# A change to a kernel

A Trainium2 kernel in Tile. Each change is traced through the code before it is run; then its result is given, and at the end why.

## The inputs

From the reference program:

~~~python
D_MODEL = 1024
BATCH = 1
SEQ = 2048
DEPTH = 1
D_INNER = D_MODEL
HEAD_DIM = 64
N_HEADS = D_INNER // HEAD_DIM
N_MIXERS = 2
GRID_W = 64
NA_ROWS = 8
NA_COLS = 16
NA_QBLOCK = 16
NA_KBLOCK = NA_QBLOCK + NA_COLS
DIL_PAIRS = ((128, 1), (512, 4), (2048, 16))
N_DIL_GROUPS = len(DIL_PAIRS)
RMS_EPS = 1e-6
NEG_INF = -1e30
kernel_name = "hybrid_natten_dilated_encoder"
_drawn_inputs = setup_inputs
def setup_inputs(seed: int = 0) -> dict:
    key = jax.random.key(seed)
    ks = jax.random.split(key, 10)
    f32 = jnp.float32
    n_in_a = 4 * D_INNER
    n_in_b = (3 * N_DIL_GROUPS + 1) * D_INNER
    return {
        "x": jax.random.normal(ks[0], (BATCH, SEQ, D_MODEL), f32),
        "norm_0": 1.0 + 0.02 * jax.random.normal(ks[1], (D_MODEL,), f32),
        "w_in_0": jax.random.normal(ks[2], (D_MODEL, n_in_a), f32) * D_MODEL ** -0.5,
        "rpb_0": 0.02 * jax.random.normal(ks[3], (N_HEADS, 2 * NA_ROWS - 1, 2 * NA_COLS - 1), f32),
        "w_out_0": jax.random.normal(ks[4], (D_INNER, D_MODEL), f32) * D_INNER ** -0.5,
        "norm_1": 1.0 + 0.02 * jax.random.normal(ks[5], (D_MODEL,), f32),
        "w_in_1": jax.random.normal(ks[6], (D_MODEL, n_in_b), f32) * D_MODEL ** -0.5,
        "w_out_1": jax.random.normal(ks[7], (D_INNER, D_MODEL), f32) * D_INNER ** -0.5,
        "norm_f": 1.0 + 0.02 * jax.random.normal(ks[8], (D_MODEL,), f32),
    }
def setup_inputs(seed=0):
    import zlib
    import numpy as np
    out = dict(_drawn_inputs(seed))
    spreads = {}
    factors = {'norm_0': 8.0, 'rpb_0': 24.106, 'norm_f': 8.985}
    for name, (base, spread) in spreads.items():
        noise = np.random.default_rng([zlib.crc32(name.encode()), seed]).standard_normal(out[name].shape)
        drawn = base * np.exp(spread * noise) if base else spread * noise
        out[name] = __import__('jax').numpy.asarray(drawn.astype(out[name].dtype))
    for name, factor in factors.items():
        out[name] = (out[name] * factor).astype(out[name].dtype)
    return out
~~~

## The kernel

This version passes the check below. Parts that the changes do not touch are left out, as marked.

~~~python
from contextlib import ExitStack
import numpy as np
import concourse.bass as bass
import concourse.tile as tile
from concourse import mybir
from concourse._compat import with_exitstack
from concourse.masks import make_identity
F32 = mybir.dt.float32
F32R = mybir.dt.float32r
BF16 = mybir.dt.bfloat16
I32 = mybir.dt.int32
AF = mybir.ActivationFunctionType
OP = mybir.AluOpType
PSUM = bass.MemoryType.PSUM
DRAM = bass.MemoryType.DRAM
S, D, H, HD = 2048, 1024, 16, 64
# ... lines 17 to 22 left out
RES_BUFS, RES_EARLY = 3, 1
# ... lines 24 to 27 left out
TAB_N = [(k1 - k0) * 24 for _, k0, k1 in TABLES]
# ... lines 29 to 48 left out
def build(ctx, tc, x, xr, xt, wg, tab, w_out, n0, nf, out):
# ... lines 50 to 57 left out
    wod = {f: dram.tile([128, 4, 2, 512], F32, name=f"wod{f}") for f in ("T1", "T2", "T3", "T4")}
# ... lines 59 to 61 left out
    one = ctx.enter_context(tc.tile_pool(name="one", bufs=1))
    xs = pool("xs", 32)
    wp = pool("wp", 8)
    raw = pool("raw", 6)
# ... lines 66 to 69 left out
    def vh(shape, dt, nm):
        if not vhalf:
            t = vp([128, 1024], dt, nm)
            vhalf.extend((t[:, :512], t[:, 512:]))
        return vhalf.pop(0)
# ... lines 75 to 79 left out
    ep = pool("ep", 2)
# ... lines 81 to 84 left out
    more = pool("more", 2)
    ev = pool("ev", 8)
    rbp = pool("rbp", 3)
# ... lines 88 to 91 left out
    z = ev([128, 512], BF16, "z")
    nc.vector.memset(z, 0.0)
    zp = bank(512, "zp")
    for _ in range(8):
        nc.tensor.matmul(zp, z[:, :128], z, start=True, stop=True)
    ident = one.tile([128, 128], F32, name="ident")
    make_identity(nc, ident)
# ... lines 99 to 101 left out
    rt = one.tile([128, 16], F32, name="rt")
    rth = one.tile([128, 8], F32, name="rth")
    g0 = one.tile([128, NK], F32, name="g0")
    accs = [one.tile([128, 512], F32, name=f"acc{i}") for i in range(2)]
    nc.scalar.dma_start(g0, n0)
    def rsqrt(y, m, n):
# ... lines 108 to 110 left out
        nc.vector.tensor_scalar(y.bitcast(I32), h, -1, 0x5F3759DF, op0=OP.mult, op1=OP.add)
        for _ in range(3):
            nc.gpsimd.tensor_tensor(a, y, y, OP.mult)
            nc.gpsimd.tensor_tensor(a, a, m, OP.mult)
            nc.gpsimd.tensor_scalar(a, a, -0.5, 1.5, op0=OP.mult, op1=OP.add)
            nc.gpsimd.tensor_tensor(y, y, a, OP.mult)
# ... lines 117 to 120 left out
    def load_item(it):
        kind, a, b = it
        t = raws[it] = raw([128, 512], F32, "raw")
# ... lines 124 to 128 left out
    def use_item(it):
        kind, a, b = it
        state["event"] = clock[0]
        t = raws.pop(it)
        if kind == "w":
# ... lines 134 to 137 left out
            split_to(wh[b][:, :, o:o + 256], wl[b][:, :, o:o + 256], t, None)
        else:
# ... lines 140 to 142 left out
            nc.vector.tensor_tensor(l, t, h.bitcast(F32), OP.subtract)
# ... lines 144 to 150 left out
    def stats(*cs):
        n = 4 * len(cs)
        m = tiny.tile([128, 8], F32, name="m")[:, :n]
        for i, c in enumerate(cs):
            ss = rows.pop(c)
            nc.vector.tensor_tensor(m[:, 4 * i:4 * i + 4], ss[:, 0:8:2], ss[:, 1:8:2], OP.add)
        nc.vector.tensor_scalar(m, m, 1.0 / D, EPS, op0=OP.mult, op1=OP.add)
        y = rt[:, 4 * cs[0]:4 * cs[0] + n]
        rsqrt(y, m, n)
        if cs[0] < 2:
            nc.gpsimd.tensor_scalar(rth[:, 4 * cs[0]:4 * cs[0] + n], y, 0.5, 1.0, op0=OP.mult, op1=OP.mult)
    dgs = {}
# ... lines 163 to 170 stand in the diff
    def spread_rstd(c):
        p = bank(512, "prb")
        h, l = dgs.pop(c)
        nc.tensor.matmul(p, onesr, h, start=True, stop=False)
        nc.tensor.matmul(p, onesr, l, start=False, stop=True)
        rb[c] = rbp([128, 512], F32, "rb")
        if c < 2:
            nc.scalar.activation(lay("k", rb[c]), of("k", p), AF.Copy)
        else:
            nc.scalar.activation(rb[c], p, AF.Copy)
    def reorder_rstd(c):
        t = rbp([128, 512], F32, "rb")
# ... lines 183 to 198 left out
    def load_ahead():
        while state["loaded"] < min(len(items), state["used"] + AHEAD):
            load_item(items[state["loaded"]])
            state["loaded"] += 1
    def consume(n, asked=False, turn=False):
        for _ in range(n):
# ... lines 205 to 214 left out
    def need(it):
        while it in items[state["used"]:]:
# ... lines 217 to 224 left out
    def store(key, lag, f):
        n = len(later)
        while n and later[n - 1][0] > clock[0] + lag:
            n -= 1
        later.insert(n, (clock[0] + lag, key, f))
    def due(n):
        clock[0] += n
        while later and later[0][0] <= clock[0]:
            later.pop(0)[2]()
    written = set()
    def must(*keys):
        assert all(k in written for k in keys), keys
        for n in range(len(later) - 1, -1, -1):
            if later[n][1] in keys:
                for _ in range(n + 1):
                    later.pop(0)[2]()
                break
    def evac(kind, hp, c, p, then):
        tmp = ev([128, 512], F32, "tmp")
        nc.vector.tensor_tensor(lay(kind, tmp), of(kind, p), lay(kind, rb[c]), OP.mult)
        then.append(lambda: give(kind, hp, c, tmp))
    def give(kind, hp, c, t, bank_=False):
        while sum(e[1][0] in "kqg" for e in later) > 1:
            later.pop(0)[2]()
        s = slice(c * 512, c * 512 + 512)
        written.add((kind, hp, c))
        to, at = (lambda o: lay(kind, o), of(kind, t)) if bank_ else (lambda o: o, t)
        if kind == "g":
            sg = ev([128, 512], F32, "sg")
            nc.scalar.activation(to(sg), at, AF.Tanh, scale=0.5)
            nc.vector.scalar_tensor_tensor(to(sg), to(sg), 1.0, at, op0=OP.add, op1=OP.mult)
            store(("g", hp, c), 12, lambda: nc.sync.dma_start(sgd[hp][:, s], sg))
            return
        if bank_:
            t = ev([128, 512], F32, kind)
            nc.scalar.activation(to(t), at, AF.Copy)
        store((kind, hp, c), 12, lambda: nc.sync.dma_start((qd if kind == "q" else kd)[hp][:, s], t))
    def evac_v(u, t, p):
        v = ev([128, 512], F32, "v")
        nc.scalar.activation(v, p, AF.Copy, scale=rth[:, t:t + 1] if t < 8 else 0.5)
        dst = vd[u].rearrange("h n d -> n h d")[t * 128:t * 128 + 128]
        written.add(("v", u, t))
        store(("v", u, t), 8, lambda: nc.sync.dma_start(dst, v.rearrange("p (h d) -> p h d", h=4)))
    order7 = (1, 6, 2, 7, 5, 4, 3)
# ... lines 269 to 281 stand in the diff
        def form(n, P):
            src = A[n, uses[P][0]]
            F[n, P] = t = wp([128, 2, 512], F32R, "f")
            split_to(t[:, 0], t[:, 1], src, HD ** -0.5 if us[n][0] == "q" else None)
        def sum_(n, f):
            a, b, o = {"S1": ("A21", "A22", OP.add), "S2": ("S1", "A11", OP.subtract),
                       "S3": ("A11", "A21", OP.subtract), "S4": ("A12", "S2", OP.subtract)}[f]
            A[n, f] = xp([128, 512], F32, "s") if f in ("S1", "S2") else A[n, {"S3": "A21", "S4": "A12"}[f]]
            nc.vector.tensor_tensor(A[n, f], A[n, a], A[n, b], o)
        def product(n, P):
# ... lines 292 to 295 left out
            x, t = X1[uses[P][1]], F.pop((n, P))
# ... lines 297 to 303 left out
        def keep(n):
            kind = us[n][0]
            U[n, 1] = ep([128, 512], F32, "p1")
            nc.scalar.activation(lay(kind, U[n, 1]), of(kind, B[n, 1]), AF.Copy)
        def add(n, i, P):
            kind = us[n][0]
            U[n, i] = xp([128, 512], F32, "u")
            nc.vector.tensor_tensor(lay(kind, U[n, i]), of(kind, B[n, P]), lay(kind, U[n, 1]), OP.add)
        def out_(n, a, c, P, u, then):
            kind, j = us[n]
            tmp = ev([128, 512], F32, "tmp")
            nc.vector.tensor_tensor(lay(kind, tmp), of(kind, B[n, P]), lay(kind, u), OP.add)
# ... lines 316 to 334 stand in the diff
                product(n, P)
                kind, j = us[n]
                now, then = then, []
                if P == 1:
                    keep(n)
                elif P == 6:
                    add(n, "2", 6)
                elif P == 2:
                    if c0 == 0:
                        evac(kind, 2 * j, c0, B[n, 2], then)
                    else:
                        then.append(lambda kind=kind, j=j, p=B[n, 2]: give(kind, 2 * j, c0, p, True))
                elif P == 7:
                    add(n, "3", 7)
                elif P == 5:
                    out_(n, 1, c0 + 1, 5, U[n, "3"], then)
                elif P == 4:
                    out_(n, 1, c0, 4, U[n, 1], then)
                elif P == 3:
                    out_(n, 0, c0 + 1, 3, U[n, "2"], then)
                for f in now:
                    f()
                ahead(i)
                also(n - last, i - 7 * n)
            for f in then:
                f()
        return ahead, run
# ... lines 362 to 364 left out
    def load_x(c0, f, k, to, cols=slice(0, 512)):
        r, c = int(f[1]) - 1, int(f[2]) - 1 + c0
        nc.sync.dma_start(to[:, cols], xt[(4 * r + k) * 128:(4 * r + k + 1) * 128, c * 512 + cols.start:c * 512 + cols.stop])
    def normed(f, c, k, t):
        nc.vector.scalar_tensor_tensor(t, t, gain(f, k), rb[c], op0=OP.mult, op1=OP.mult)
    def split_to(h, l, t, scale):
        if scale is None:
            nc.scalar.activation(h, t, AF.Copy)
            nc.vector.tensor_tensor(l, t, h.bitcast(F32), OP.subtract)
        else:
            nc.scalar.activation(h, t, AF.Copy, scale=scale)
            nc.vector.scalar_tensor_tensor(l, t, scale, h.bitcast(F32), op0=OP.mult, op1=OP.subtract)
    VR, W = {}, {}
    def load_v0(u, a, b, t=None, cols=slice(0, 512), by=nc.sync):
        key = u, a, b
        if key not in VR:
            VR[key] = t or raw([128, 512], F32, "raw")
        o = 512 * b
        by.dma_start(VR[key][:, cols], wg[KINDS["v"] + 2 * u + a, :, o + cols.start:o + cols.stop])
    def split_v(u, a, b, ks=(0, 1), by=None, fresh=True):
        t = VR[u, a, b].rearrange("p (k c) -> p k c", c=256)
        if ks[0] == 0 and (a == 0 if by is None else a == 1) and fresh:
# ... lines 387 to 389 left out
        if by is None:
            nc.scalar.activation(h, t[:, k], AF.Copy)
        else:
            by.tensor_copy(h, t[:, k])
        nc.vector.tensor_tensor(l, t[:, k], h.bitcast(F32), OP.subtract)
# ... lines 395 to 398 left out
    def values_of(X1, u, ts, ks):
        for t in ts:
            if ks[0] == 0:
                ps[t] = bank(512, "pv")
        for k in ks:
            x = X1["B%d%d" % (k // 4 + 1, ts[0] // 4 % 2 + 1)][k % 4]
            h, l = W[u, k // 2][0][:, k % 2], W[u, k // 2][1][:, k % 2]
            for m, (a, b) in enumerate(((x[0], h), (x[0], l), (x[1], h))):
                for t in ts:
# ... lines 408 to 417 left out
    def weights_ahead(k, i):
        b = RW.setdefault(k, {})
        if i == 0:
            t = mkp([128, 3, 512], F32, "raww")
            b.update(zip(("B11", "B12", "B21", "B22"), [t[:, j] for j in range(3)] + [lp([128, 512], F32, "raww")]))
# ... lines 423 to 425 left out
        if 3 <= i <= 6:
            to, x_, y_, o = (("B22", "B22", "B12", OP.subtract), ("B12", "B12", "B11", OP.subtract),
                             ("B11", "B11", "B22", OP.add), ("B21", "B21", "B11", OP.subtract))[i - 3]
            nc.vector.tensor_tensor(b[to], b[x_], b[y_], o)
        if 7 <= i <= 10:
            f, t = (("T2", b["B11"]), ("T3", b["B22"]), ("T1", b["B12"]), ("T4", b["B21"]))[i - 7]
            h, l = ev([128, 512], F32R, "wh"), t.bitcast(F32R)
            split_to(h, l, t, None)
            for m, v in enumerate((h, l)):
                written.add(("wo", k, f, m))
                store(("wo", k, f, m), 6, lambda m=m, v=v: nc.sync.dma_start(wod[f][:, k, m], v.bitcast(F32)))
    X2 = {}
    L2 = {}
    more_rows = {}
    def stage_one():
# ... lines 441 to 447 stand in the diff
              for f in ("B11", "B21", "B22")}
        spot = mkp([128, 3, 512], F32, "spot")
        land = {f: [p([128, 512], F32, "land") for _ in range(4)] for f, p in (("x22", xp), ("x11", vh))}
        land["x12"] = fours(kp, 2, F32)
# ... lines 452 to 458 stand in the diff
        def split(f, t, k, scale=None):
            if f == "T4":
                X1.setdefault(f, []).append((xs([128, 512], F32R, "h"), xs([128, 512], F32R, "l")))
            elif f[0] == "T":
                X1.setdefault(f, []).append((next(slots), next(slots)))
            split_to(*X1[f][k], t, -1.0 if f == "T3" else scale and gain(scale, k))
        rows_in = {}
        def load_rows(*hs):
            for t, j in hs:
                rows_in[t, j] = row_at.pop(0)
                nc.sync.dma_start(rows_in[t, j], xr[t * 128:t * 128 + 128, 512 * j:512 * j + 512])
        def square_rows(*hs):
# ... lines 471 to 478 stand in the diff
            if m < 8 and i == 2:
                more_rows[m] = xp([128, 512], F32, "row"), xp([128, 512], F32, "row")
                for j in range(2):
                    nc.sync.dma_start(more_rows[m][j], xr[(8 + m) * 128:(9 + m) * 128, 512 * j:512 * j + 512])
            if m < 8 and i == 6:
                for j, t in enumerate(more_rows.pop(m)):
                    square(8 + m, j, t)
                if m in (3, 7):
                    stats(2 + m // 4)
            if (n, i) == (-3, 1):
                diagonal(2)
            if (n, i) == (-3, 3):
                spread_rstd(2)
            if (n, i) == (-3, 5):
                spot2 = mkp([128, 3, 512], F32, "spot")
                L2["x11"] = [spot2[:, k] for k in range(3)] + [lp([128, 512], F32, "land")]
                for k in range(4):
                    load_x(2, "x11", k, L2["x11"][k])
            if (n, i) == (-2, 2):
                L2["x21"] = [xp([128, 512], F32, "land") for _ in range(4)]
                for k in range(4):
                    load_x(2, "x21", k, L2["x21"][k])
# ... lines 501 to 503 left out
            if (n, i) == (-3, 4):
                diagonal(3)
            if n == 0:
                if i == 0:
                    for a, b in ((0, 0), (1, 0), (0, 1)):
                        load_v0(0, a, b)
                    X2["B11"] = [(xs([128, 512], F32R, "h"), xs([128, 512], F32R, "l")) for _ in range(4)]
                    for k in (0, 1):
                        split_to(*X2["B11"][k], L2["x11"][k], None)
                elif i == 1:
                    for a, b in ((1, 1), (0, 2), (1, 2)):
                        load_v0(0, a, b)
                    for k in (2, 3):
                        split_to(*X2["B11"][k], L2["x11"][k], None)
                    split_v(0, 0, 0)
                    split_v(0, 1, 0)
                elif i == 2:
                    X2["B21"] = [(xs([128, 512], F32R, "h"), xs([128, 512], F32R, "l")) for _ in range(4)]
                    split_v(0, 0, 1)
                elif i == 3:
                    split_v(0, 1, 1)
                    L2["x12"] = [vh([128, 512], F32, "land") for _ in range(4)]
                    for k in range(4):
                        load_x(2, "x12", k, L2["x12"][k])
                    for a in range(2):
                        load_v0(0, a, 3)
                elif i in (4, 5):
                    for k in (0, 1) if i == 4 else (2, 3):
                        split_to(*X2["B21"][k], L2["x21"][k], None)
                    if i == 5:
                        split_v(0, 0, 2)
# ... lines 535 to 541 stand in the diff
        nc.scalar.activation(onesr, ones, AF.Copy)
        load_v0(0, 1, 0, cols=parts_[0])
        load_x(0, "x11", 0, land["x11"][0], parts_[1])
        load_v0(0, 0, 0, cols=parts_[1])
        load_v0(0, 1, 0, cols=parts_[1])
        load("x11", 1)
        for b in (1, 2, 3):
# ... lines 549 to 555 left out
        for b in range(2):
            for a in range(2):
                load_v0(1, a, b)
                load_v0(1, a, b + 2)
                load("x12", 2 * b + a)
        for k in range(4):
            load("x22", k)
        halves_of = lambda c: [(4 * c + t, j) for t in range(4) for j in range(2)]
        U = {}
        blocks = {"A11": (0, 0), "A12": (0, 2), "A21": (1, 0), "A22": (1, 2)}
        places_v = {"S1": "A21", "S2": "A11", "S3": "A21", "S4": "A21"}
        WV_ = {}
# ... lines 568 to 570 left out
        def sum_v(f, *qs):
            x, y, o = {"S1": ("A21", "A22", OP.add), "S2": ("A21", "A11", OP.subtract),
                       "S3": ("A22", "A11", OP.subtract), "S4": ("A12", "A11", OP.subtract)}[f]
            for a, b in qs:
                nc.vector.tensor_tensor(raw_v(places_v[f], a, b), raw_v(x, a, b), raw_v(y, a, b), o)
        def form_v(f, b, as_=(0, 1)):
            if as_[0] == 0:
                WV_[f, b] = wp([128, 2, 512], F32R, "wh"), wp([128, 2, 512], F32R, "wl")
# ... lines 579 to 585 stand in the diff
        step = [0]
        def products_v(P, ts, ks):
            f = uses[P][0]
            for t in ts:
                if P == bank_of[P] and ks[0] == 0:
                    B[P, t] = bank(512, "pv")
                for k in ks:
                    x = X1[uses[P][1]][k]
                    h, l = (w[:, k % 2] for w in WV_[f, k // 2])
                    for m, (a, b) in enumerate(((x[0], h), (x[0], l), (x[1], h))):
                        while plan and plan[0][0] <= step[0]:
                            plan.pop(0)[1]()
                        nc.tensor.matmul(B[bank_of[P], t], a[:, t * 128:t * 128 + 128], b,
                                         start=P == bank_of[P] and k == 0 and m == 0, stop=k == 3 and m == 2,
                                         skip_group_check=True)
                        due(1)
                        step[0] += 1
        def send_v(u, t, v):
# ... lines 604 to 610 stand in the diff
            U[1, t] = xp([128, 512], F32, "u")
            nc.scalar.activation(U[1, t], B[1, t], AF.Copy)
        def add_v(to, P, t, x, made=None):
            U[to, t] = made or U[x, t]
            nc.vector.tensor_tensor(U[to, t], B[bank_of[P], t], U[x, t], OP.add)
        def t1(*ks):
            for k in ks:
                nc.vector.tensor_tensor(land["x12"][k], land["x12"][k], land["x11"][k], OP.subtract)
        def y1(*ks):
            for k in ks:
                T2[k] = ev([128, 512], F32, "y")
                nc.scalar.activation(T2[k], land["x12"][k], AF.Copy, scale=gain("x11", k))
        def less(to, x, *ks):
            for k in ks:
# ... lines 625 to 631 stand in the diff
                split(f, T2[k] if f == "T2" else land[x[:3]][k], k, x if f[0] == "B" else "x11" if f == "T1" else None)
        qs = [(a, b) for b in range(2) for a in range(2)]
        def at(n, f, *a):
            plan.append((n, lambda: f(*a)))
            plan.sort(key=lambda e: e[0])
        def copy_v(t):
            C11[t] = ev([128, 512], F32, "v")
# ... lines 639 to 702 stand in the diff
                for h in range(2):
                    for a in ((1, 0) if h == 0 else ()):
                        t = raw_v("A11", a, 0).rearrange("p (k c) -> p k c", c=256)
                        s = slice(a * 256, a * 256 + 256)
                        hi, lo = (w[:, :1, s] for w in WV_["A11", 0])
                        if a:
                            nc.vector.tensor_copy(hi, t[:, :1])
                        else:
                            split_to(*(t_[:, parts_[h]] for t_ in X1["B11"][0]), land["x11"][0][:, parts_[h]], gain("x11", 0))
                            nc.scalar.activation(hi, t[:, :1], AF.Copy)
                        nc.vector.tensor_tensor(lo, t[:, :1], hi.bitcast(F32), OP.subtract)
                    if h:
                        split_to(*(t_[:, parts_[h]] for t_ in X1["B11"][0]), land["x11"][0][:, parts_[h]], gain("x11", 0))
                    products_v(1, (2 * h, 2 * h + 1), (0,))
                continue
            for a in range(2):
                t = raw_v("A11", a, 0).rearrange("p (k c) -> p k c", c=256)
                s = slice(a * 256, a * 256 + 256)
                split_to(*(w[:, 1:, s] for w in WV_["A11", 0]), t[:, 1:], None)
            cut("B11", "x11", 1)
            products_v(1, range(4), (1,))
        products_v(1, range(4), (2, 3))
        products_v(2, range(4), (0, 1))
        products_v(2, range(4), (2, 3))
        for P in (5, 6, 7, 4, 3):
            products_v(P, range(4), (0,))
            products_v(P, range(4), (1,))
            products_v(P, range(4), (2, 3))
# ... lines 731 to 736 stand in the diff
        x22 = [xp([128, 512], F32, "land") for _ in range(4)]
        sixth = sixths()
        for k in range(4):
            load_x(2, "x22", k, x22[k])
        slots = {"T2": places_of([(emp, 4)] + [(kp, 2)] * 2),
                 "T3": places_of([(sp, 1)] * 2 + sixth),
                 "T4": places_of([(vh, 1)] * 4 + [(emp, 4)])}
        def also(n, i):
            if then:
                then.pop(0)()
            if -10 <= n < -2:
                weights_ahead(*divmod(7 * (n + 10) + i, 14))
            if (n, i) == (-1, 5):
                again = mkp([128, 3, 512], F32, "again")
                L2["x12"] = [again[:, k] for k in range(3)] + [lp([128, 512], F32, "again")]
                for k in range(4):
                    load_x(2, "x12", k, L2["x12"][k])
            if n == 0:
                if i == 0:
# ... lines 756 to 758 left out
                    for k in range(4):
                        normed("x12", 3, k, L2["x12"][k])
                if i in (1, 2, 3):
                    consume(1)
                if i == 4:
                    consume(1)
                    X2["B12"] = [(xs([128, 512], F32R, "h"), xs([128, 512], F32R, "l")) for _ in range(4)]
                if i in (4, 5):
                    for k in (0, 1) if i == 4 else (2, 3):
                        split_to(*X2["B12"][k], L2["x12"][k], None)
                if i in (5, 6):
                    consume(2)
        ahead, run = seven_products(units_two, 2, X2, also)
        def pair(u, ts, *do):
            for b in range(4):
                values_of(X2, u, ts, (2 * b, 2 * b + 1))
                if b < len(do):
                    do[b]()
        def both(*fs):
            return lambda: [f() for f in fs]
        def block(f, x, *ks):
            def g():
                if f not in X2:
                    X2[f] = [(xs([128, 512], F32R, "h"), xs([128, 512], F32R, "l")) for _ in range(4)]
                for k in ks:
                    normed(f, 3, k, x[k])
                    split_to(*X2[f][k], x[k], None)
# ... lines 786 to 790 left out
        def v(u, *ts):
            return lambda: [evac_v(u, t, ps[t]) for t in ts]
        def t123(*ks):
            def g():
                for k in ks:
                    a, b, c = x11[k], x12[k], x22[k]
                    e = nc.gpsimd if k == 3 else nc.vector
                    e.tensor_tensor(c, c, b, OP.subtract)
                    e.tensor_tensor(b, b, a, OP.subtract)
                    e.tensor_tensor(a, a, c, OP.add)
            return g
        def t4(*ks):
            def g():
                for k in ks:
                    nc.gpsimd.tensor_tensor(x21[k], x21[k], x11[k], OP.subtract)
            return g
        def form(f, x, *ks):
            def g():
                for k in ks:
                    h, l = next(slots[f]), next(slots[f])
                    X2.setdefault(f, []).append((h, l))
                    split_to(h, l, x[k], None)
            return g
        def t1(*ks):
            def g():
                for k in ks:
                    split_to(*X2["B12"][k], x12[k], None)
                X2["T1"] = X2["B12"]
            return g
# ... lines 820 to 829 stand in the diff
        for k in range(NK):
            for c in (2, 3):
                hh[k, c], hl[k, c] = X2["B%d%d" % (k // 4 + 1, c - 1)][k % 4]
    def values_left():
        for t in range(8, 16):
            c, o = t // 4, slice(t % 4 * 128, t % 4 * 128 + 128)
            p = bank(512, "pv")
# ... lines 837 to 840 left out
            for k in range(NK):
                if t >= 13 and ready["loaded"] < 2 and og_ready(ready["loaded"]):
# ... lines 843 to 848 left out
                for m, (x_, w_) in enumerate(((hh[k, c], h), (hh[k, c], l), (hl[k, c], h))):
# ... lines 850 to 920 left out
    def scores(i, between=None):
# ... lines 922 to 924 left out
        for C in cs:
# ... lines 926 to 929 left out
            for h, b in enumerate(FOURS[C % 2]):
# ... lines 931 to 937 left out
            got.append((C, pst))
        ST[i] = st = tiny.tile([128, 12], F32, name="st")
        for j, (C, pst) in enumerate(got):
# ... lines 941 to 951 left out
    def normalise(i):
        st = ST.pop(i)
        nc.vector.reciprocal(st[:, 8:12], st[:, 4:8])
        for j, C in enumerate(pairs[i][2]):
            for s in range(2):
# ... lines 957 to 959 left out
                else:
                    nc.gpsimd.tensor_scalar(X[i, C][s], X[i, C][s], st[:, o:o + 1], 1.0, op0=OP.mult, op1=OP.mult)
    def turns(m):
# ... lines 963 to 966 left out
        for j in range(3):
# ... lines 968 to 970 left out
            for s in range(2):
                for C in range(4):
                    for h in range(2):
# ... lines 974 to 976 left out
                        nc.tensor.transpose(to_, XF[2 * m + C // 2, C][s][q, j * k:j * k + k], ident[q, q])
# ... lines 978 to 981 left out
    def values(m):
# ... lines 983 to 985 left out
        vt = VT.pop((p, T))
        t = PT.pop(m).rearrange("p (s b q) -> p s b q", s=2, q=64)
        for C in range(4):
            X.pop((2 * m + C // 2, C))
            XF.pop((2 * m + C // 2, C))
# ... lines 991 to 997 left out
        og = ev([128, 512], F32, "og")
        nc.vector.tensor_tensor(og, o, SG.pop((p, T)), OP.mult)
# ... lines 1000 to 1003 left out
        def direct():
# ... lines 1005 to 1007 left out
            nc.vector.tensor_tensor(l, og[:, :256], h.bitcast(F32), OP.subtract)
# ... lines 1009 to 1012 left out
    def late_loads():
        for j in range(2):
            nc.sync.dma_start(accs[j], bass.AP(tensor=nf.tensor, offset=nf.offset + 512 * j,
                                               ap=[[0, 128], [1, 512]]))
            store(("nf", j), 40, lambda j=j: nc.scalar.activation(accs[j], accs[j], AF.Copy, scale=(0.5 * D) ** 0.5))
        late["nf"] = accs
    RES, G, Y = {}, {}, {}
    tiles = S // 256
# ... lines 1021 to 1028 left out
    def load_og(n):
        T, i = divmod(n, 4)
        must(*[("og", p, T) for p in range(NP) if slot(T, p) < parts(n)])
        if n == 1:
            G[n] = [ep([128, 4, 128], F32, "ograw") for _ in range(2)]
            for j, t in enumerate(G[n]):
# ... lines 1035 to 1040 left out
    def load_res(n, j):
        RES[n, j] = rbp([128, 512], F32, "xr")
        nc.sync.dma_start(RES[n, j], x[n * 128:n * 128 + 128, 512 * j:512 * j + 512])
    def split_og(n):
# ... lines 1045 to 1047 left out
        for j in range(2):
# ... lines 1049 to 1051 left out
            nc.vector.tensor_tensor(l[:, s], r, h[:, s].bitcast(F32), OP.subtract)
        G[n] = [(h[:, i], l[:, i]) for i in range(parts(n))]
        if parts(n) < NK:
            q = slice(n % 4 * 128, n % 4 * 128 + 128)
            G[n].append((LAST[n // 4][0][:, q], LAST[n // 4][1][:, q]))
    squared = [0]
    def add_rows(n, j, ps):
        xr = RES.pop((n, j))
# ... lines 1060 to 1062 left out
        y, st = (raw if j else ev)([128, 512], F32, "y"), Y[n][1]
        Y[n][0].append(y)
# ... lines 1065 to 1069 left out
    def finish(n):
# ... lines 1071 to 1076 left out
        def scale():
            for j in range(2):
                nc.vector.scalar_tensor_tensor(y[j], y[j], r, late["nf"][j], op0=OP.mult, op1=OP.mult)
# ... lines 1080 to 1086 left out
        else:
            roots.append((clock[0] + 8, n, root, scale, send))
    roots = []
    ended = [False]
    def run_roots():
        while roots and (roots[0][0] <= clock[0] or ended[0]):
            _, n, root, scale, send = roots.pop(0)
# ... lines 1094 to 1098 left out
    for k, (n, j) in enumerate(turns_):
        place.setdefault(n, k)
    ready = dict(loaded=0, split=0, res=RES_EARLY)
    late["loaded_at"] = {}
    def more_og():
        n = ready["loaded"]
        load_og(n)
        late["loaded_at"][n] = now()
        ready["loaded"] += 1
    def split_first(n):
        if ready["split"] == n < ready["loaded"] and whole(n):
            split_og(n)
            ready["split"] += 1
    split_run = [-1]
    def split_rows():
        n = ready["split"]
        if n < ready["loaded"] and "turn" in ready and place[n] <= ready["turn"] + (1 if split_run[0] == runs[0] else 3) and now() - late["loaded_at"][n] >= 40 and whole(n) \
                and sum(1 if len(g) == 2 else 2 for g in G.values()) <= 6:
            split_og(n)
            ready["split"] += 1
            split_run[0] = runs[0]
            return True
    def outputs():
        loaded_at = late["loaded_at"]
        def more_rows():
            load_res(*turns_[ready["res"]])
            ready["res"] += 1
        def ahead(k, i=0):
            n = ready["loaded"]
            if n < tiles and place[n] <= k + 4 and og_ready(n):
                more_og()
            if ready["res"] < min(squared[0] + RES_BUFS, k + 3, len(turns_)):
                more_rows()
            n = ready["split"]
            ready["turn"] = k
            if ended[0] and n < ready["loaded"] and place[n] <= k + 2 and now() - loaded_at[n] >= 28 and whole(n):
                split_og(n)
                ready["split"] += 1
        for k, (n, j) in enumerate(turns_):
            while n >= ready["loaded"]:
                ahead(k)
                if n >= ready["loaded"]:
                    yield None
            while n >= ready["split"]:
                while not whole(ready["split"]):
                    yield None
                split_og(ready["split"])
                ready["split"] += 1
            p = bank(512, "po")
            who = {slot(n // 4, q): q for q in range(NP)}
            for i in range(NK):
                gh, gl = G[n][i]
                q = who[i]
                while (q, j) not in woh:
# ... lines 1153 to 1161 left out
                ahead(k, i)
            while k >= ready["res"]:
# ... lines 1164 to 1169 left out
    def get4():
        return free4.pop(0) if free4 else wp([128, 1024], F32, "t4")
    def get2():
        if not free2 or grow and fed[0] >= 576:
            return grow.pop(0)([128, 512], F32, "t2")
        return free2.pop(0)
    WO = {}
    A, F, B, U, R, STF = {}, {}, {}, {}, {}, {}
# ... lines 1178 to 1183 left out
    def load_a(n, t=None):
# ... lines 1185 to 1188 left out
        A[n, "a"] = t.rearrange("p s c -> p (s c)")
        A[n, "A11"], A[n, "A12"] = (t[:, 4 * j:4 * j + 4].rearrange("p s c -> p (s c)") for j in range(2))
    def load_b(n, ts):
        T, i = 2 + n // 2, 2 * n % 4 + 1
        must(*[("og", p, T) for p in range(NP)])
        for j, t in enumerate(ts):
            A[n, "A2%d" % (j + 1)] = t
            nc.sync.dma_start(t.rearrange("p (s c) -> p s c", c=128), ogd[T][:, i, 4 * j:4 * j + 4])
    def row(n, a):
        return (8 + 2 * n + a) * 128
    def load_r(n, a, c):
        R[n, a, c] = t = get2()
        nc.sync.dma_start(t, x[row(n, a):row(n, a) + 128, 512 * c:512 * c + 512])
    def sum_a(n, f):
        a, b, o = {"S1": ("A21", "A22", OP.add), "S2": ("S1", "A11", OP.subtract),
                   "S3": ("A11", "A21", OP.subtract), "S4": ("A12", "S2", OP.subtract)}[f]
        A[n, f] = get2() if f in ("S1", "S2") else A[n, {"S3": "A21", "S4": "A12"}[f]]
        nc.vector.tensor_tensor(A[n, f], A[n, a], A[n, b], o)
    def form_a(n, P):
        F[n, P] = t = freer.pop(0) if freer else wp([128, 2, 512], F32R, "f")
        a = A[n, uses[P][0]]
        nc.scalar.activation(t[:, 0], a, AF.Copy)
        def low():
            nc.vector.tensor_tensor(t[:, 1], a, t[:, 0].bitcast(F32), OP.subtract)
            for v in {3: ("a",), 6: ("S2",), 5: ("S1",), 7: ("A21",), 4: ("A22",)}.get(P, ()):
# ... lines 1214 to 1216 left out
        if P in (1, 6, 5):
# ... lines 1218 to 1279 left out
    def evac_o(n, P):
# ... lines 1281 to 1296 left out
        elif P == 7:
# ... lines 1298 to 1301 left out
            waits.pop(n, lambda: None)()
# ... lines 1303 to 1346 left out
        def at(t, f, *a):
            store(("tail",), t, lambda: f(*a))
# ... lines 1349 to 1368 left out
        for n, P in order_t:
# ... lines 1370 to 1462 left out
def kernel(**inputs):
# ... lines 1464 to 1482 left out
    args = [nc.dram_tensor(f"in_{n}_dram", a.shape, mybir.dt.from_np(a.dtype), kind="ExternalInput").ap()
            for n, a in arrays.items()]
    args.append(nc.dram_tensor("out_0_dram", (S, D), F32, kind="ExternalOutput").ap())
# ... lines 1486 to 1490 left out
~~~

## The check

Each version is built for the chip and then run in the instruction-level simulator with its race detector on. The run must end, and the outputs must be finite and agree with the reference within bounds. A version can fail by a data race, a semaphore race, a deadlock, NaN or inf, wrong values, a read of memory that it has not written, or a refusal by the build. The simulator fills memory that was never written with NaN and refuses most reads of bytes that still belong to an earlier tile. Tile gives a tile its slot at its first write; tiles of one tag take their slots in the order in which the code first writes them, while other ready work may be reordered; a deadlock over slots is found when the kernel is built.

## Change 1, to the kernel above

~~~diff
--- before.py
+++ after.py
@@ -163,8 +163,8 @@
     def diagonal(c):
         dg = ev([128, 512], F32, "dg")
         for i in range(4):
-            nc.vector.tensor_scalar(dg[:, i * 128:(i + 1) * 128], ident, rt[:, 4 * c + i:4 * c + i + 1], None,
-                                    op0=OP.mult)
+            nc.gpsimd.tensor_scalar(dg[:, i * 128:(i + 1) * 128], ident, rt[:, 4 * c + i:4 * c + i + 1], 1.0,
+                                    op0=OP.mult, op1=OP.mult)
         dgs[c] = h, l = ev([128, 512], F32R, "dgh"), ev([128, 512], F32R, "dgl")
         nc.scalar.activation(h, dg, AF.Copy)
         nc.vector.tensor_tensor(l, dg, h.bitcast(F32), OP.subtract)
@@ -269,13 +269,13 @@
     uses = {1: ("A11", "B11"), 2: ("A12", "B21"), 3: ("S4", "B22"), 4: ("A22", "T4"),
             5: ("S1", "T1"), 6: ("S2", "T2"), 7: ("S3", "T3")}
     quarter = {"A11": 0, "A12": 1, "A21": 2, "A22": 3}
-    def seven_products(us, c0, X1, also):
+    def seven_products(us, c0, X1, also, lead=lambda i: 6, homes={}):
         seq = [(n, P) for n in range(len(us)) for P in order7]
         last = len(us) - 1
         A, F, B, U = {}, {}, {}, {}
-        made = [0]
+        made, sums = [0], []
         def load_w(n, f):
-            A[n, f] = raw([128, 512], F32, "raw")
+            A[n, f] = homes.get((n, f)) or raw([128, 512], F32, "raw")
             k, j = us[n]
             b = 512 * quarter[f]
             nc.sync.dma_start(A[n, f], wg[KINDS[k] + j, :, b:b + 512])
@@ -316,19 +316,21 @@
             if c0 == 0:
                 nc.gpsimd.tensor_tensor(tmp, tmp, rb[c], OP.mult)
             then.append(lambda: give(kind, 2 * j + a, c, tmp))
-        def ahead(i, lead=6):
+        def ahead(i, more=0):
             n, j = divmod(i, 7)
             if j == 5 and n + 2 <= last:
                 for f in ("A21", "A22", "A11"):
                     load_w(n + 2, f)
             if j == 0 and n + 1 <= last:
                 load_w(n + 1, "A12")
-            while made[0] < len(seq) and made[0] <= i + lead:
+            while made[0] < len(seq) and made[0] <= i + lead(i) + more:
                 form(*seq[made[0]])
                 made[0] += 1
             f = {0: "S1", 1: "S2", 2: "S3", 4: "S4"}.get(j)
             if f and n + 1 <= last:
-                sum_(n + 1, f)
+                sums.append((n + 1, f))
+            if sums and (sums[0][1] != "S4" or made[0] > 7 * sums[0][0] + 2):
+                sum_(*sums.pop(0))
         def run():
             then = []
             for i, (n, P) in enumerate(seq):
@@ -441,7 +443,7 @@
         us = [("k", j) for j in range(4)] + [(k, j) for j in range(4) for k in "qg"]
         for u, a, b in ((0, a, b) for b in range(4) for a in range(2)):
             VR[u, a, b] = xs([128, 512], F32, "raw")
-        for a, b in ((a, b) for b in range(3) for a in range(2)):
+        for a, b in ((a, b) for b in (2, 0, 1) for a in range(2)):
             VR[1, a, b] = raw([128, 512], F32, "raw")
         VR[1, 0, 3], VR[1, 1, 3] = accs
         X1 = {f: [(xs([128, 512], F32R, "h"), xs([128, 512], F32R, "l")) for _ in range(4)]
@@ -452,7 +454,7 @@
         land["x12"] += fours(kp, 2, F32)
         sixth = sixths()
         land["x21"] = [spot[:, k] for k in range(3)] + [lp([128, 512], F32, "land")]
-        row_at = [rbp([128, 512], F32, "row") for _ in range(3)]
+        row_at = [rbp([128, 512], F32, "row") for _ in range(2)]
         slots = places_of([(sp, 1)] * 2 + sixth + [(emp, 4)] * 2 + [(kp, 2)] * 2 + [(vh, 1)] * 2 + [(qp, 1)] * 2)
         def load(f, k):
             load_x(0, f, k, land[f][k])
@@ -471,8 +473,11 @@
             for t, j in hs:
                 row_at.append(rows_in.pop((t, j)))
                 square(t, j, row_at[-1])
+        begun = []
         def also(n, i):
             m = n + len(us) - 1
+            if begun:
+                begun.pop(0)()
             if (m, i) == (4, 0):
                 reorder_rstd(0)
                 reorder_rstd(1)
@@ -535,7 +540,8 @@
                         split_v(0, 1, 2)
         norms = {(-2, 3): ("x11", 0), (-2, 5): ("x11", 1), (-1, 0): ("x11", 2), (-1, 1): ("x11", 3),
                  (-1, 3): ("x21", 0), (-1, 4): ("x21", 1), (-1, 5): ("x21", 2), (-1, 6): ("x21", 3)}
-        ahead, run = seven_products(us, 0, X1, also)
+        ahead, run = seven_products(us, 0, X1, also, lambda i: min(3 + max(i, 0) // 2, 6),
+                                    {(0, "A11"): accs[0], (0, "A12"): accs[1]})
         parts_ = slice(0, 256), slice(256, 512)
         load_v0(0, 0, 0, cols=parts_[0], by=nc.scalar)
         load_x(0, "x11", 0, land["x11"][0], parts_[0])
@@ -579,7 +585,12 @@
             for a in as_:
                 t = raw_v(places_v.get(f, f), a, b).rearrange("p (k c) -> p k c", c=256)
                 s = slice(a * 256, a * 256 + 256)
-                split_to(WV_[f, b][0][:, :, s], WV_[f, b][1][:, :, s], t, None)
+                h, l = WV_[f, b][0][:, :, s], WV_[f, b][1][:, :, s]
+                if (f, b, a) == ("A12", 0, 1):
+                    nc.vector.tensor_copy(h, t)
+                    nc.vector.tensor_tensor(l, t, h.bitcast(F32), OP.subtract)
+                else:
+                    split_to(h, l, t, None)
         bank_of = {1: 1, 2: 1, 3: 5, 6: 6, 7: 6, 4: 6, 5: 5}
         B = {}
         plan = []
@@ -604,7 +615,10 @@
             dst = vd[u].rearrange("h n d -> n h d")[t * 128:t * 128 + 128]
             written.add(("v", u, t))
             store(("v", u, t), 8, lambda: nc.sync.dma_start(dst, v.rearrange("p (h d) -> p h d", h=4)))
-        def scaled(u, t, v):
+        def add_u3(t):
+            add_v(3, 7, t, 1, ev([128, 512], F32, "u3"))
+        def scaled(u, t, of_, i):
+            v = of_[i]
             nc.scalar.activation(v, v, AF.Copy, scale=rth[:, t:t + 1])
             send_v(u, t, v)
         def keep_v(t):
@@ -625,7 +639,7 @@
                 t = land[x][k]
                 nc.vector.scalar_tensor_tensor(T2[k] if to == "T2" else t, t, gain(x, k), T2[k], op0=OP.mult, op1=OP.subtract)
         T2 = {}
-        spare = [ep([128, 512], F32, "u") for _ in range(2)] + [more([128, 512], F32, "u") for _ in range(2)]
+        spare = [p([128, 512], F32, "u") for p in (ep, more, more, rbp)]
         C11 = {}
         def cut(f, x, *ks):
             for k in ks:
@@ -639,64 +653,83 @@
             nc.scalar.activation(C11[t], B[1, t], AF.Copy)
         def one_row(h):
             load_rows(h)
+        jobs = []
+        def job(ready, due_, ops, f, *a):
+            jobs.append((ready, due_, len(jobs), ops, f, a))
         at(12, form_v, "A11", 1)
         at(13, cut, "B11", "x11", 2, 3)
         for k in range(4):
-            at(14 + 6 * k, cut, "B21", "x21", k)
+            at((16, 22, 40, 46)[k], cut, "B21", "x21", k)
         for b in range(2):
-            at(20 + 12 * b, form_v, "A12", b)
+            at(21 + 21 * b, form_v, "A12", b)
         for t in range(4):
             at(31 + 6 * t, keep_v, t)
             at(79 + 6 * t, copy_v, t)
-        for i, q in enumerate(qs):
-            at(46 + 4 * i, sum_v, "S1", q)
-            at(50 + 6 * i, t1, i)
-            at(66 + 8 * i, cut, "T1", "x12", i)
-            at(80 + 4 * i, sum_v, "S2", q)
-            at(60 + 8 * i, y1, i)
-            at(98 + 4 * i, less, "T2", "x22", i)
-            at(114 + 8 * i, cut, "T2", None, i)
-            at(150 + 4 * i, less, "T3", "x11", i)
-            at(140 + 4 * i, sum_v, "S3", q)
-            at(166 + 6 * i, cut, "T3", "x11_", i)
-            at(206 + 3 * i, sum_v, "S4", q)
-            at(184 + 4 * i, less, "T4", "x21", i)
-            at(200 + 6 * i, cut, "T4", "x21_", i)
-            at(258 + 5 * i, cut, "B22", "x22", i)
-        for b in range(2):
-            at(62 + 10 * b, form_v, "S1", b)
-            at(112 + 8 * b, form_v, "S2", b)
-            at(156 + 10 * b, form_v, "S3", b)
-            at(216 + 9 * b, form_v, "A22", b)
-            at(256 + 9 * b, form_v, "S4", b)
+        by = (0, 12, 24, 27)
+        for P, f, x, src, ready in ((5, "T1", t1, "x12", 46), (6, "T2", less, "x22", 84), (7, "T3", less, "x11", 130),
+                                    (4, "T4", less, "x21", 130)):
+            start = {5: 96, 6: 144, 7: 192, 4: 240}[P] - 12
+            for k in range(4):
+                d = start + by[k]
+                if f == "T1":
+                    job(ready, d - 5, 1, t1, k)
+                    job(ready, d, 1, cut, f, src, k)
+                    job(ready, d + 1, 0, y1, k)
+                else:
+                    job(ready, d - 5, 1, less, f, src, k)
+                    job(ready, d, 1, cut, f, src, k)
+        for P, f, start in ((5, "S1", 84), (6, "S2", 132), (7, "S3", 180), (4, "A22", 228), (3, "S4", 276)):
+            for b in range(2):
+                d = start + 24 * b
+                if f != "A22":
+                    job(46, d - 9, 1, sum_v, f, (0, b))
+                    job(46, d - 6, 1, sum_v, f, (1, b))
+                job(46, d, 2, form_v, f, b)
+        for k in range(4):
+            job(46, 276 + by[k], 1, cut, "B22", "x22", k)
         for t in range(4):
-            at(175 + 6 * t, lambda t=t: add_v(2, 6, t, 1, spare[t]))
-            at(223 + 6 * t, lambda t=t: add_v(3, 7, t, 1, ev([128, 512], F32, "u3")))
-            at(225 + 6 * t, lambda t=t: add_v(3, 5, t, 3))
-            at(271 + 6 * t, lambda t=t: add_v(1, 4, t, 1))
-            at(319 + 6 * t, lambda t=t: add_v(2, 3, t, 2))
-            at(266 + 4 * t, lambda t=t: scaled(0, t, C11[t]))
-            at(276 + 10 * t, lambda t=t: scaled(1, t, U[1, t]))
-            at(280 + 4 * t, lambda t=t: scaled(1, 4 + t, U[3, t]))
-            at(321 + 6 * t, lambda t=t: scaled(0, 4 + t, U[2, t]))
+            job(175 + 6 * t, 160 + 6 * t, 1, add_v, 2, 6, t, 1, spare[t])
+            job(223 + 6 * t, 200 + 6 * t, 1, add_u3, t)
+            job(225 + 6 * t, 280 + 3 * t, 1, add_v, 3, 5, t, 3)
+            job(271 + 6 * t, 310 + 8 * t, 1, add_v, 1, 4, t, 1)
+            job(303 + 2 * t, 290 + 2 * t, 0, scaled, 0, t, C11, t)
+            job(301 + 2 * t, 290 + 2 * t, 0, scaled, 1, 4 + t, U, (3, t))
+            job(290 + 4 * t, 334 + t, 0, scaled, 1, t, U, (1, t))
         hs = halves_of(0) + halves_of(1)
         for i, h in enumerate(hs):
-            at(100 + 8 * i, load_rows, h)
-            at(122 + 8 * i, square_rows, h)
-        at(262, stats, 0, 1)
-        at(276, ahead, -9, -1)
-        at(280, ahead, -8, -1)
-        at(284, diagonal, 0)
-        at(290, ahead, -7, -1)
-        at(294, ahead, -6, -1)
-        at(298, diagonal, 1)
-        at(302, ahead, -5)
-        at(306, lambda: spread_rstd(0))
-        at(310, ahead, -4)
-        at(317, lambda: spread_rstd(1))
-        at(318, ahead, -3)
-        at(324, ahead, -2)
-        at(331, ahead, -1)
+            at(96 + 9 * i, load_rows, h)
+            at(113 + 9 * i, square_rows, h)
+        job(255, 255, .3, stats, 0, 1)
+        at(250, ahead, -9)
+        job(314, 303, 0.7, diagonal, 0)
+        job(323, 312, 0.7, diagonal, 1)
+        job(280, 284, 0, ahead, -8)
+        job(282, 304, 1, ahead, -7)
+        job(286, 308, 1, ahead, -6)
+        job(292, 322, 1, ahead, -5)
+        job(300, 326, 2, ahead, -3)
+        job(314, 328, 1, ahead, -2)
+        job(320, 334, 1, ahead, -1)
+        cursor = 60
+        made_at = {}
+        def made_for(e):
+            f, a = e[4:]
+            if f is cut:
+                return made_at.get((a[0], a[-1]), 0)
+            if f is form_v:
+                return max(made_at.get((a[0], (q, a[1])), 0) for q in (0, 1))
+            return 0
+        while jobs:
+            ready = [e for e in jobs if max(e[0], made_for(e)) <= cursor]
+            if not ready:
+                cursor = min(max(e[0], made_for(e)) for e in jobs)
+                continue
+            e = min(ready, key=lambda e: e[1:3])
+            jobs.remove(e)
+            at(cursor, e[4], *e[5])
+            cursor += 2.8 * e[3]
+            if e[4] in (less, t1, sum_v):
+                made_at["T1" if e[4] is t1 else e[5][0], e[5][-1]] = cursor + 3
         for k in range(2):
             if k == 0:
                 WV_["A11", 0] = wp([128, 2, 512], F32R, "wh"), wp([128, 2, 512], F32R, "wl")
@@ -731,6 +764,9 @@
         while plan:
             plan.pop(0)[1]()
         VR.clear()
+        begun.extend([lambda: [spread_rstd(0)] + [add_v(2, 3, t, 2) for t in (0, 1)],
+                      lambda: [spread_rstd(1)] + [add_v(2, 3, t, 2) for t in (2, 3)]]
+                     + [lambda ts=ts: [scaled(0, 4 + t, U, (2, t)) for t in ts] for ts in ((0, 1), (2, 3))])
         run()
     def stage_two():
         x12, x11, x21 = L2["x12"], L2["x11"], L2["x21"]
@@ -820,10 +856,10 @@
         pair(0, (8, 9), both(w(0, 3), lambda: spread_rstd(3)), block("B12", x12, 0, 1), block("B12", x12, 2, 3),
              block("B22", x22, 0, 1))
         pair(0, (10, 11), both(v(0, 8, 9), block("B22", x22, 2, 3)), both(t123(0), t123(3)), t123(1), t123(2))
-        pair(0, (12, 13), v(0, 10, 11), form("T3", x22, 0, 1), both(form("T3", x22, 2, 3), lambda: ahead(-9, -1)),
+        pair(0, (12, 13), v(0, 10, 11), form("T3", x22, 0, 1), both(form("T3", x22, 2, 3), lambda: ahead(-9, -7)),
              form("T2", x11, 0, 1))
-        pair(0, (14, 15), both(v(0, 12, 13), form("T2", x11, 2, 3), lambda: ahead(-8, -1)), lambda: ahead(-7, -1),
-             both(lambda: ahead(-6, -1), lambda: ahead(-5), t1(0, 1)), both(lambda: ahead(-4), lambda: ahead(-3), lambda: ahead(-2)))
+        pair(0, (14, 15), both(v(0, 12, 13), form("T2", x11, 2, 3), lambda: ahead(-8, -7)), lambda: ahead(-7, -7),
+             both(lambda: ahead(-6, -7), lambda: ahead(-5), t1(0, 1)), both(lambda: ahead(-4), lambda: ahead(-3), lambda: ahead(-2)))
         ahead(-1)
         then = [both(v(0, 14, 15), t1(2, 3)), both(t4(0, 1, 2, 3), form("T4", x21, 0)), form("T4", x21, 1, 2), form("T4", x21, 3)]
         run()
~~~

### Trace

1. Hunks in order.
- `diagonal`: the scaling moves to `nc.gpsimd` with a second multiply by 1.0 (SBUF `ident`, `rt`, `dg`).
- `seven_products`: `lead` becomes a function, `homes` gives tiles to some weights, `sums` is a queue with a gate on "S4".
- `stage_one`: `VR[1,..]` tile() order; `row_at` 3 to 2; `begun`; `accs` as homes of unit 0's A11 and A12.
- `form_v`: one A12 quarter is copied by VectorE.
- `spare`: ep 1, more 2, rbp 1.
- The fixed `at` steps become `jobs` put in order by a cursor. `spread_rstd(0)`, `spread_rstd(1)`, `add_v(2, 3, ..)` and the last `scaled` move into `also`.
- Stage two: `ahead(-9,-1)` becomes `ahead(-9,-7)`.

2. `diagonal` operands. `ident`, `rt` and `dg` are all SBUF, and the Trainium skill bars GpSimd only from PSUM ("PSUM — Partial Sum Buffer"). `normalise` issues the same pointer-scalar-then-1.0 form on gpsimd. Legal.

3. Rows with two tiles. `load_rows` runs at 96+9i, `square_rows` at 113+9i. Load 0 at 96, load 1 at 105, square 0 at 113 returns a tile, load 2 at 114. Generally square i-2 is at 95+9i, one step before load i at 96+9i. Last load 231, last square 248. `row_at.pop(0)` never meets an empty list.

4. Cursor, early part. Each op costs 2.8. The question is whether a gated `form_v` or `cut` can be overtaken by a job that overwrites its source. From 60:
- sums S1 b0 at 60 and 62.8; t1(0) 65.6; y1(0) 68.4; form S1 b0 71.2; cut T1 0 76.8; cut T1 1 79.6;
- S1 b1 sums 82.4 and 85.2; form 93.6; cuts T1 2, 3 at 99.2 and 102.
P=5 begins at step 96 and looks up k=2 at 120, so every name exists.
- S2 b0 sums 104.8 and 107.6; form 116; cuts T2 0, 1 at 121.6 and 124.4; S2 b1 form 138.4; cuts T2 2, 3 at 144 and 146.8. P=6 starts at 144 and needs b=1 at 168.
- S3 b0 sums 149.6 and 152.4; form 160.8.
Sum S3 writes A21, where S1 sits, but form S1 b1 was at 93.6.

5. Accumulated banks are the dangerous part. `bank_of` puts 6, 7 and 4 in one bank, so `add_v(2, 6, t, ..)` must read after P=6 finishes bank t (174+6t) and before P=7's first matmul there, at 192+3t. Cursor: t=0 at 177.6, t=1 at 183.2, t=2 at 188.8, t=3 at 194.4. Limits 192, 195, 198, 201. All are inside, with 6.6 steps left at t=3.

6. Same test for `add_u3`: ready 223+6t, limit 240+3t. Continuing: form S3 b1 at 197.2, cut T3 3 202.8, less T4 0 205.6, form A22 b0 208.4, cut T4 0 214, less T4 1, 2, 3 at 216.8, 219.6, 222.4. `add_u3` 0 lands at 225.2; cut T4 1 228; `add_u3` 1 230.8; cut T4 2 233.6; `add_u3` 2 236.4; form A22 b1 239.2; `add_u3` 3 244.8. Limits 240, 243, 246, 249. It holds, with little room.

7. S4 overwrites A21 while form S3 might be pending: sums S4 b0 run at 250.4 and 253.2, form S3 b1 ran at 197.2. Closed. Stats at 256, after square 248. Then cut B22 0 at 256.84, form S4 b0 259.64, `add_v(3, 5, ..)` at 265.24, 268.04, 270.84, 276.44. Limit is P=3's first write into bank 5 at 288+3t. Closed. S4 b1 sums 279.24 and 282.04, form at 290.44, needed at 312. B22 cuts end at 287.64; k=2 is looked up at 312.

8. Scale after add. `scaled(1, 4 + t, U, (3, t))` is ready at 301+2t, after all of step 7's adds. `add_v(1, 4, t, 1)` has both lower ready and lower due than `scaled(1, t, ..)`: 271+6t against 290+4t, 310+8t against 334+t. Order kept. U[1,t] is not changed before 301, so `add_u3` reads the kept P1.

9. Slots in xs: 8 raw u=0 tiles, 16 for B11 and B21 leave 8, which T4 takes from 214. B22's first writes need the u=0 tiles, whose last readers are the S4 sums. B22 0 follows both S4 b0 sums; B22 2 (284.84) follows both S4 b1 sums. Enough. In ev, y tiles are last read by less T4 (205 to 222), ahead of each u3; the scaled tiles' stores come due by about 318, and none depends on the diagonals.

10. `accs` as homes. They hold `VR[1,0,3]` and `VR[1,1,3]`, that is A22 b=1. Last readers: S3 b1 sums (172, 174.8) and form A22 b1 (239.2). `at(250, ahead, -9)` loads A11 after that; A12 comes with `ahead(-7)` near 296. The overwrite follows the last read in code.

11. Lead and gate. ahead(-8) 282, -7 296, -6 299, then -5, -3, -2, -1 keep that order by due. Omitted -4 has j=3, which adds no load or sum. With lead 3: ahead(-3) forms seq 0, -2 seq 1 (S2, summed at -6), -1 seq 2 (A12), so made=3 > 2 and S4 runs then, after A12's form. Unit 1: S4 queued at i=4, where lead 5 gives made=10 > 9. Stage two: -9+6-7 and so on equals the old i-1.

12. `begun`: in the first `also`, `spread_rstd(0)` gives rb[0] before evac at i=2; `spread_rstd(1)` at i=1 is before P=5 at i=4. B[5] stays live until then; bank-1 and bank-6 tiles are done, so free PSUM exists by that count. The `bank` and xp lines are left out. U[2,3] in rbp plus rb[0], rb[1] makes three; it is done by i=3 plus the store lag, before `reorder_rstd` at (4,0).

13. Weighing. No printed line yields a fault. The riskiest access is `add_u3` for t=3 reading bank 6 at 244.8 with P=4's first matmul there at 249; `job(223 + 6 * t, 200 + 6 * t, ..)` with its low due closes it. What remains is slot waiting in pools whose lines are left out. The forecast is that the check is passed.

Verdict before the run: it passes the check (chance of passing: 85 in 100).

### Result

The version passed the check. It also gave the right result on a Trainium2 chip.

## Why change 1 passed

A near version deadlocked:

~~~text
DeadlockException: Deadlock detected!
Tile p1_985 (needed by I-986, InstActivation from kernel.py::307) is waiting for a slot of tag 'ep' of pool 'ep' (bufs=2); all of that tag's slots are held by u_265, u_266.
If the tiles on a line above must be live at the same time, raise bufs= for their tag or give some of them another tag.
  line 1504, in kernel: with tile.TileContext(nc) as tc:
~~~

From that version to this one (the hunks that bear on the fault; 6 others are left out):

~~~diff
--- before.py
+++ after.py
@@ -453,5 +455,5 @@
         sixth = sixths()
         land["x21"] = [spot[:, k] for k in range(3)] + [lp([128, 512], F32, "land")]
-        row_at = [rbp([128, 512], F32, "row") for _ in range(3)]
+        row_at = [rbp([128, 512], F32, "row") for _ in range(2)]
         slots = places_of([(sp, 1)] * 2 + sixth + [(emp, 4)] * 2 + [(kp, 2)] * 2 + [(vh, 1)] * 2 + [(qp, 1)] * 2)
         def load(f, k):
@@ -633,5 +640,5 @@
                 nc.vector.scalar_tensor_tensor(T2[k] if to == "T2" else t, t, gain(x, k), T2[k], op0=OP.mult, op1=OP.subtract)
         T2 = {}
-        spare = [ep([128, 512], F32, "u") for _ in range(2)] + [more([128, 512], F32, "u") for _ in range(2)]
+        spare = [p([128, 512], F32, "u") for p in (ep, more, more, rbp)]
         C11 = {}
         def cut(f, x, *ks):
@@ -686,14 +693,15 @@
             job(225 + 6 * t, 280 + 3 * t, 1, add_v, 3, 5, t, 3)
             job(271 + 6 * t, 310 + 8 * t, 1, add_v, 1, 4, t, 1)
-            job(266 + 4 * t, 266 + 4 * t, 0, scaled, 0, t, C11, t)
-            job(280 + 4 * t, 290 + 4 * t, 0, scaled, 1, 4 + t, U, (3, t))
+            job(303 + 2 * t, 290 + 2 * t, 0, scaled, 0, t, C11, t)
+            job(301 + 2 * t, 290 + 2 * t, 0, scaled, 1, 4 + t, U, (3, t))
+            job(290 + 4 * t, 334 + t, 0, scaled, 1, t, U, (1, t))
         hs = halves_of(0) + halves_of(1)
         for i, h in enumerate(hs):
-            at(100 + 8 * i, load_rows, h)
-            at(122 + 8 * i, square_rows, h)
-        job(262, 262, 1, stats, 0, 1)
+            at(96 + 9 * i, load_rows, h)
+            at(113 + 9 * i, square_rows, h)
+        job(255, 255, .3, stats, 0, 1)
         at(250, ahead, -9)
-        job(299, 303, 0.7, diagonal, 0)
-        job(312, 312, 0.7, diagonal, 1)
+        job(314, 303, 0.7, diagonal, 0)
+        job(323, 312, 0.7, diagonal, 1)
         job(280, 284, 0, ahead, -8)
         job(282, 304, 1, ahead, -7)
@@ -749,5 +767,5 @@
         begun.extend([lambda: [spread_rstd(0)] + [add_v(2, 3, t, 2) for t in (0, 1)],
                       lambda: [spread_rstd(1)] + [add_v(2, 3, t, 2) for t in (2, 3)]]
-                     + [lambda t=t: scaled(*t) for t in [(1, t, U, (1, t)) for t in range(4)] + [(0, 4 + t, U, (2, t)) for t in range(4)]])
+                     + [lambda ts=ts: [scaled(0, 4 + t, U, (2, t)) for t in ts] for ts in ((0, 1), (2, 3))])
         run()
     def stage_two():
~~~

The weak place is pool `ep`, `bufs=2`. `keep` takes a slot there for each unit's `U[n, 1]`, first at i=0 of `run()`, before `also` calls any `begun` entry. A `spare` tile is freed only after `add_v(2, 3, t, 2)`, `scaled(0, 4 + t, ..)` and its store.

The near version took two `spare` tiles from `ep`. Its `begun` list held eight single `scaled` calls after the two spread entries, so the tiles of t=0 and t=1 were scaled only at i=6 and i=7, after `keep(0)` was written. The message matches: `p1_985` waits, and `u_265` and `u_266` hold both slots. Why the scheduler could not bring their release forward is not printed.

Here `p([128, 512], F32, "u") for p in (ep, more, more, rbp)` puts one tile in `ep`, so `keep(0)` has the other slot. For unit 1 at i=7, the `ep` tile of t=0 is scaled at i=2, with its store due 8 clock counts later, because `begun` now scales in pairs and `scaled(1, t, ..)` became jobs.

The tile moved to `rbp` fits because `row_at` holds two tiles instead of three: 2 + 1 fills its three slots. The deciding rule, that a first write waits for a free slot of its tag, comes from the message.

The trace in hindsight. The schedule recounts as written: the `add_v(2, 6, ..)` reads at 177.6 to 194.4, `add_u3` at 225.2 to 244.8 against limits 240 to 249, and the last S4 sums at 279.24 and 282.04. Those steps closed the bank and overwrite risks. The deciding place was only listed in step 1 ("`spare`: ep 1, more 2, rbp 1"); no step counted `ep` slots against `keep`, though step 12 did count `rbp` correctly. Steps 12 and 13 left free banks and unseen pools to left-out lines; the result settles that slot doubt for the build.

To carry over. When working tiles borrow slots from a pool that the next phase also uses, count that pool's slots at the next phase's first write, and check that each borrowed tile's last use is written before the write that needs its slot.
